# A change to a kernel

A Trainium2 kernel in raw Bass. Each change is traced through the code before it is run; then its result is given, and at the end why.

## The inputs

From the reference program:

~~~python
D_MODEL = 1024
BATCH = 1
SEQ = 512
DEPTH = 1
POOL_WIDTH = D_MODEL // 2
POOL_GROUPS = 4
POOL_GROUP_WIDTH = POOL_WIDTH // POOL_GROUPS
POOL_WINDOWS = (2, 4, 8, 16)
CONV_WIDTH = D_MODEL // 2
CONV_KERNEL = 31
N_BRANCHES = 2
IN_WIDTH = POOL_WIDTH + 2 * CONV_WIDTH + N_BRANCHES * D_MODEL
PEER_HEADS = 8
PEER_KEY_DIM = 256
PEER_HALF_DIM = PEER_KEY_DIM // 2
N_KEYS = 128
N_EXPERTS = N_KEYS * N_KEYS
PEER_TOPK_HALF = 16
PEER_TOPK = 16
PEER_CHUNK = 128
N_MOD = 6
EPS = 1e-6
HEAD_DIM = 64
N_DIFF_HEADS = (D_MODEL // 2) // (2 * HEAD_DIM)
N_DIL_HEADS = (D_MODEL // 2) // HEAD_DIM
DIFF_WIDTH = N_DIFF_HEADS * 2 * HEAD_DIM
DIL_WIDTH = N_DIL_HEADS * HEAD_DIM
MIX_WIDTH = DIFF_WIDTH + DIL_WIDTH
D_FF = 256 * ((8 * D_MODEL // 3 + 255) // 256)
DILATED_CONFIGS = ((128, 1), (512, 4), (2048, 16))
NUM_BUCKETS = 32
MAX_DISTANCE = 2048
N_BIAS_COLS = 2 * N_DIFF_HEADS + N_DIL_HEADS
Q_BLOCK = 128
_drawn_inputs = setup_inputs
def setup_inputs(seed=0):
    out = dict(first_inputs(seed))
    for name, value in second_inputs(seed + 1).items():
        if name != "x":
            out[name + "_2"] = value
    return out
def setup_inputs(seed=0):
    import zlib
    import numpy as np
    out = dict(_drawn_inputs(seed))
    spreads = {}
    factors = {'ada_b': 4.127,
     'norm1_g': 4.018,
     'b_in': 8.0,
     'pool_scale': 5.26,
     'dw_bias': 21.537,
     'conv_ln_g': 13.855,
     'conv_ln_b': 60.373,
     'norm2_g': 10.03,
     'lambda_q1_2': 2.762,
     'lambda_k2_2': 7.878,
     'ffn2_norm_2': 3.183}
    for name, (base, spread) in spreads.items():
        noise = np.random.default_rng([zlib.crc32(name.encode()), seed]).standard_normal(out[name].shape)
        drawn = base * np.exp(spread * noise) if base else spread * noise
        out[name] = __import__('jax').numpy.asarray(drawn.astype(out[name].dtype))
    for name, factor in factors.items():
        out[name] = (out[name] * factor).astype(out[name].dtype)
    return out
~~~

## The kernel

This version passes the check below. Parts that the changes do not touch are left out, as marked.

~~~python
import math
from contextlib import ExitStack
from itertools import cycle
import numpy as np
import concourse.bass as bass
from concourse import mybir
F32 = mybir.dt.float32
F32R = mybir.dt.float32r
U32 = mybir.dt.uint32
ALU = mybir.AluOpType
ACT = mybir.ActivationFunctionType
AX_X = mybir.AxisListType.X
P = 128
S = 512
D = 1024
KT = D // P
TT = S // P
POOL_WINDOWS = (2, 4, 8, 16)
PAD_POOL = 16
CONV_K = 31
PAD_CONV = CONV_K - 1
CW = 512
CT = CW // P
HEADS = 8
TOPK = 16
N_KEYS = 128
EXPERT_TILES = N_KEYS
DENSE = 384
DT = DENSE // P
SLOTS = HEADS * TOPK
D_FF = 256 * ((8 * D // 3 + 255) // 256)
FT = D_FF // P
DH = 64
DIFF_HEADS = 4
DIL_HEADS = 8
N_MAPS = 2 * DIFF_HEADS + DIL_HEADS
LAM0 = 0.8 - 0.6 * math.exp(-0.3 * 0)
EPS = 1e-6
NEG = -1.0e30
BIAS_L = 640
SLAB = 8
RAW_SLOTS = 6
SPLIT_SLOTS = 3
GELU_SLOTS = 4
UP_PER_HEAD = 5
KEPT_BACK = 68
BIAS_HEAD = 2
BIAS_PARTS = 8
BLOCKS_PER_GROUP = 2
GROUPS_PER_TILE = SLAB // BLOCKS_PER_GROUP
ACT_SLOTS = 4
ROWS = 6
UNITS_AHEAD = 4
QK_PAIRS = [(c, 4 + c) for c in range(4)] + [(8 + c, 12 + c) for c in range(4)]
COPY_LAG = 4
HOT_SLOTS = 3
G_TILES = 4
G_SLOTS = 3
CHUNK = 32
TOK4 = 4
GROUPS4 = DENSE // TOK4
ROUTE_OPS = 72
COLS = {}
# ... lines 64 to 70 left out
N_COLS = _n
class Lane:
    def __init__(self, engine):
        self.engine, self.seen = engine, {}
    def wait_ge(self, sem, value):
        if value > self.seen.get(sem.name, 0):
            self.seen[sem.name] = value
            self.engine.wait_ge(sem, value)
def build(nc, t):
    ctx = ExitStack()
    with ctx:
        program(nc, t, ctx)
def program(nc, t, ctx):
    def sb(name, shape, dt=F32, stack=ctx):
        return stack.enter_context(nc.sbuf_tensor(name, shape, dt))
    sm = {}
    def semaphores(names):
        for name in names.split():
            sm[name] = ctx.enter_context(nc.semaphore(name))
    semaphores("cols_in const_in x_in pool_w_in keys_in table_in att_in bias_out chunk_out0 chunk_out1 g_in0 g_in1 g_in2 out_done")
    semaphores(" ".join(f"gelu_kept{i}" for i in range(GELU_SLOTS)))
    semaphores(" ".join(f"gelu_in{i}" for i in range(GELU_SLOTS)))
# ... lines 93 to 97 left out
    semaphores("square square_add square_last norm_sum norm_root norm_inv scaled h_hi h_lo h_lo_pool")
    semaphores("pads p_out window mixed a_out sig_out glu tap0 tap1 tap2 tap3 conv_sum centered conv_sq conv_sqsum conv_root "
               "conv_inv pool_mm pool_scaled b_hi b_lo ln_y ln_sig ln_out gates merge_p merge_c merge_add m_hi m_lo x_mix")
    semaphores("q_out h_mm h_tok scores route soft_e soft gated sel_mm sel_t gate_tok hot_dve hot_mm staged")
# ... lines 102 to 104 left out
    banks = [ctx.enter_context(nc.psum_tensor(f"bank{i}", [P, S], F32)) for i in range(8)]
# ... lines 106 to 110 left out
    window_fix = sb("window_fix", [P, CT, PAD_POOL])
# ... lines 112 to 136 left out
    mixed = sb("mixed", [P, CT, S], stack=mix)
    pool_w = sb("pool_w", [P, CT, P], stack=mix)
    front = ExitStack()
    p_pad = sb("p_pad", [P, CT, PAD_POOL + S], stack=front)
    a_val = sb("a_val", [P, S], stack=front)
    glu = sb("glu", [P, CT, PAD_CONV + S], stack=front)
    pooled = sb("pooled", [P, 2, PAD_POOL + S], stack=front)
# ... lines 144 to 190 left out
    mult = sb("mult", [P, S], stack=att)
# ... lines 192 to 199 left out
    def col(name, k, w=1):
        base, width = COLS[name]
        assert k + w <= width
        return cols[:, base + k:base + k + w]
    def modc(part, k, w=1):
        return mod[:, part * KT + k:part * KT + k + w]
    stream, slab_of = [], {}
    def plan(name, slabs, key=None):
        for n in slabs:
            if key:
                slab_of[key, n] = sum(1 for s in stream if s[1])
            stream.append((t[name][n], key))
# ... lines 212 to 256 left out
    def done_slab(key, n):
        return sm["blocks"], end_of[slab_of[key, n]]
    def done_down(f, n):
        return sm["blocks"], end_of[slab_of[f"ffn_down{f}", 0] - 1] + FT * (n + 1)
    b_out_done = 16 * 2 * BIAS_PARTS
    chunks = DENSE // CHUNK
    def chunks_out(lane):
        lane.wait_ge(sm["chunk_out0"], 16 * chunks // 2)
        lane.wait_ge(sm["chunk_out1"], 16 * chunks // 2)
    def tensor_program():
# ... lines 267 to 269 left out
        def claim(turn, key, n, sem, value):
            b = next(turn)
            if b in emptied:
                pe.wait_ge(*emptied[b])
            emptied[b] = (sem, value)
            banks_of[key, n] = banks[b]
            return banks[b]
        def three(out, a_hi, a_lo, b_hi, b_lo, start, stop):
            te.matmul(out, a_hi, b_hi, start=start, stop=False)
            te.matmul(out, a_hi, b_lo, start=False, stop=False)
            te.matmul(out, a_lo, b_hi, start=False, stop=stop).then_inc(sm["blocks"], 1)
        def project(k, bank, a_hi, a_lo, tiles, ready, first=0, tokens=S):
            pe.wait_ge(*lo_event[k])
            for j, kt in enumerate(tiles):
                pe.wait_ge(*ready(kt))
                cut = slice((first + j) * P, (first + j + 1) * P)
                three(bank[:, 0:tokens], w_hi[:, k % SPLIT_SLOTS, cut], w_lo[:, k % SPLIT_SLOTS, cut], a_hi[:, kt, 0:tokens],
                      a_lo[:, kt, 0:tokens], j == 0, j == len(tiles) - 1)
        def project_both(k, bank_a, bank_b, a_hi, a_lo, ready):
            for kt in range(KT):
                pe.wait_ge(*ready(kt))
                for kk, bank in ((k, bank_a), (k + 1, bank_b)):
                    pe.wait_ge(*lo_event[kk])
                    cut = slice(kt * P, (kt + 1) * P)
                    three(bank[:], w_hi[:, kk % SPLIT_SLOTS, cut], w_lo[:, kk % SPLIT_SLOTS, cut], a_hi[:, kt, :], a_lo[:, kt, :],
                          kt == 0, kt == KT - 1)
        def ada_sum(part):
            bank = claim(turn, "ada", part, sm["mod"], part + 1)
            pe.wait_ge(sm["const_in"], 80)
            pe.wait_ge(sm["ada_step"], KT * (part + 1))
            for n in range(KT):
                a = te.matmul(bank[:, n:n + 1], ada_acc[:, part % 2, n * P:(n + 1) * P], ones[:, 0:1], start=True, stop=True)
            a.then_inc(sm["ada_sum"], 1)
        def norm_ones(n):
            bank = claim(turn, "norm", n, sm["norm_root"], n + 1)
            if n == 0:
                pe.wait_ge(sm["square_add"], KT - 1)
            else:
                pe.wait_ge(sm["square_last"], n)
            te.matmul(bank[:], ones[:], sq_sum[:], start=True, stop=True).then_inc(sm["norm_sum"], 1)
# ... lines 310 to 332 left out
        for c in range(CT):
            bank = claim(turn, "pool", c, sm["pool_scaled"], c + 1)
            pe.wait_ge(sm["mixed"], c + 1)
            te.matmul(bank[:], pool_w[:, c, :], mixed[:, c, :], start=True, stop=True).then_inc(sm["pool_mm"], 1)
        bank = claim(turn, "conv_sq", 0, sm["conv_root"], 1)
        for c in range(CT):
# ... lines 339 to 351 left out
        def up(b, turn):
            project(slab_of["up", b], claim(turn, "up", b, sm["gelu"], b + 1), h_hi, h_lo, range(KT), h_ready(KT), tokens=DENSE)
        def head_scores(h):
            pe.wait_ge(sm["keys_in"], 16)
            for half in range(2):
                bank = claim(side, "scores", 2 * h + half, sm["route"], ROUTE_OPS * h + 20 * (half + 1))
                pe.wait_ge(sm["q_out"], 2 * h + half + 1)
                for tt in range(TT):
                    a = te.matmul(bank[:, tt * P:(tt + 1) * P], q_t[:, h % 2, half, tt * P:(tt + 1) * P], keys[:, half, :],
                                  start=True, stop=True)
                a.then_inc(sm["scores"], 1)
        def last_tokens():
            pe.wait_ge(sm["h_tok"], 1)
            for half in range(2):
                bank = claim(main, "h_tok", half, sm["h_tok"], half + 2)
                for j in range(KT // 2):
                    kt = half * KT // 2 + j
                    te.matmul(bank[:, j * P:(j + 1) * P], h_hi[:, kt, DENSE:S], ident_r[:], start=True, stop=False)
                    a = te.matmul(bank[:, j * P:(j + 1) * P], h_lo[:, kt, DENSE:S], ident_r[:], start=False, stop=True)
                a.then_inc(sm["h_mm"], 1)
# ... lines 372 to 394 left out
        def up_blocks():
            for n in range(b, KEPT_BACK):
                k, bank = slab_of["up", n], claim(main, "up", n, sm["gelu"], n + 1)
                pe.wait_ge(*lo_event[k])
                for kt in range(KT):
                    cut = slice(kt * P, (kt + 1) * P)
                    three(bank[:, 0:DENSE], w_hi[:, k % SPLIT_SLOTS, cut], w_lo[:, k % SPLIT_SLOTS, cut], h_hi[:, kt, 0:DENSE],
                          h_lo[:, kt, 0:DENSE], kt == 0, kt == KT - 1)
                    yield
# ... lines 404 to 406 left out
        for n, src in enumerate((sel_s, sel_i[:, 0], sel_i[:, 1])):
# ... lines 408 to 470 left out
        def mixed_ready(kt):
            return (sm["h_lo_pool"], kt // 3 + 1) if kt % 3 == 2 else (sm["h_lo"], 3 * KT + kt - kt // 3 + 1)
        for half in range(2):
# ... lines 474 to 484 left out
        def project_queries_keys():
            for i, n in enumerate(n for pair in QK_PAIRS for n in pair):
                k, bank = slab_of["qk", n], claim(qk_banks, "qk", i, sm["qk_out"], i + 1)
                pe.wait_ge(*lo_event[k])
                for kt in range(KT):
                    cut = slice(kt * P, (kt + 1) * P)
                    three(bank[:], w_hi[:, k % SPLIT_SLOTS, cut], w_lo[:, k % SPLIT_SLOTS, cut], h_hi[:, kt, :], h_lo[:, kt, :],
                          kt == 0, kt == KT - 1)
                    yield
        qk_work, n_blocks = project_queries_keys(), 0
        def unit_scores(n):
            head, qt = units[n]
            width = (qt + 1) * P
            for mid in maps_of(head):
                qi, ki, off, _ = maps[mid]
                pe.wait_ge(sm["qk_out"], qk_place[qi] + 1)
                pe.wait_ge(sm["qk_out"], qk_place[ki] + 1)
                rows = slice(off, off + DH)
                bank = claim(score_banks, "score", map_place(n, mid), sm["biased"], map_place(n, mid) + 1)
                te.matmul(bank[:, 0:width], qk_t[rows, qi, width - P:width], qk_t[rows, ki, 0:width], start=True, stop=True).then_inc(
                    sm["score_mm"], 1)
        def unit_turn(n):
            head, qt = units[n]
            pe.wait_ge(sm["mapped"], n + 1)
            bank = claim(turn_banks, "turn", n, sm["turned"], n + 1)
            for kt in range(qt + 1):
                a = te.transpose(bank[:, kt * P:(kt + 1) * P], probs[:, n % UNITS_AHEAD, 0, kt * P:(kt + 1) * P], ident[:])
            a.then_inc(sm["turn_mm"], 1)
# ... lines 513 to 526 left out
        def sub_norms():
            for c in range(DIFF_HEADS):
                yield
                pe.wait_ge(sm["sub_sq"], c + 1)
                bank = claim(turn_banks, "sub", c, sm["sub_var"], c + 1)
                te.matmul(bank[:], ones[:], tmp[:, c, :], start=True, stop=True).then_inc(sm["sub_mm"], 1)
                yield
# ... lines 534 to 561 left out
    def scalar_program():
# ... lines 563 to 565 left out
        def ahead(u):
            while next_hi[0] < min(u + SPLIT_SLOTS, n_slabs):
                k = next_hi[0]
                next_hi[0] += 1
                i = raw_of[k]
                ac.wait_ge(sm[f"raw_in{i % RAW_SLOTS}"], 16 * (i // RAW_SLOTS + 1))
                if k >= SPLIT_SLOTS:
                    ac.wait_ge(sm["blocks"], end_of[k - SPLIT_SLOTS])
                se.copy(w_hi[:, k % SPLIT_SLOTS, :], raw[:, i % RAW_SLOTS, :]).then_inc(sm["w_hi"], 1)
        def square(n, k):
            if k == 0:
                ac.wait_ge(sm["norm_sum"], n)
                se.activation(sq_sum[:], x[:, 0, :], ACT.Square).then_inc(sm["square"], 1)
            else:
                ring(n, k)
                se.activation(sq[:, k % 2, :], x[:, k, :], ACT.Square).then_inc(sm["square"], 1)
        def ring(n, k):
            if n == 0:
                if k > 2:
                    ac.wait_ge(sm["square_add"], k - 2)
            else:
                before = KT - 1 + (n - 1) * (KT - 2)
                if k > 2:
                    ac.wait_ge(sm["square_add"], before + k - 2)
                else:
                    ac.wait_ge(sm["square_add"], before)
                    ac.wait_ge(sm["square_last"], n - 1)
        def norm_root(n, out):
            ac.wait_ge(sm["norm_sum"], n + 1)
            se.activation(out[:], banks_of["norm", n][:], ACT.Sqrt, scale=1.0 / D, bias=eps[:]).then_inc(sm["norm_root"], 1)
        se.dma_start(cols[:], t["cols"]).then_inc(sm["cols_in"], 16)
        for dst, name in ((ones, "ones"), (ident, "ident"), (window_fix, "window_fix"), (iota128, "iota128"), (iota16, "iota16")):
            se.dma_start(dst[:], t[name]).then_inc(sm["const_in"], 16)
        ac.wait_ge(sm["cols_in"], 16)
        se.activation(c_act[:], col("c", 0, 8), ACT.Sigmoid).then_inc(sm["c_sig"], 1)
        se.dma_start(x[:], t["x"]).then_inc(sm["x_in"], 16)
        ac.wait_ge(sm["x_in"], 16)
        for k in range(KT):
            square(0, k)
        ac.wait_ge(sm["pads"], 1)
        norm_root(0, rstd)
        ahead(0)
# ... lines 608 to 612 left out
        for c in range(CT):
            ahead(slab_of["in", c])
            ac.wait_ge(*done_slab("in", c))
            se.activation(p_pad[:, c, PAD_POOL:], banks_of["p", c][:], ACT.Identity, bias=col("b_in", c)).then_inc(sm["p_out"], 1)
        for c in range(CT):
            ahead(slab_of["in", 4 + 2 * c])
# ... lines 619 to 662 left out
        def gelu_out(b):
            s = b % GELU_SLOTS
            if GELU_SLOTS <= b < KEPT_BACK + GELU_SLOTS:
                ac.wait_ge(sm[f"gelu_kept{s}"], 16 * (b // GELU_SLOTS))
            if b >= KEPT_BACK + GELU_SLOTS:
                ac.wait_ge(sm["act_lo"], b - KEPT_BACK - GELU_SLOTS + 1)
            ac.wait_ge(*done_slab("up", b))
            se.activation(gelu[:, s, :], banks_of["up", b][:, 0:DENSE], ACT.Gelu_apprx_tanh).then_inc(sm["gelu"], 1)
            if b < KEPT_BACK:
                ac.wait_ge(sm["gelu"], b + 1)
                se.dma_start(t["gelu_scratch"][b], gelu[:, s, :]).then_inc(sm[f"gelu_kept{s}"], 16)
        def q_out(n):
            ahead(slab_of["query", n])
            if n >= 4:
                ac.wait_ge(sm["scores"], 2 * (n // 2 - 1))
            ac.wait_ge(*done_slab("query", n))
            se.copy(q_t[:, n // 2 % 2, n % 2, :], banks_of["query", n][:]).then_inc(sm["q_out"], 1)
        def bias_rows(part):
            kind, q = divmod(part, BIAS_PARTS)
            some = slice(q * P // BIAS_PARTS, (q + 1) * P // BIAS_PARTS)
            ac.wait_ge(sm["bias_row"], 4)
            se.dma_start(b_dram[some, kind * 8:kind * 8 + 8, :].rearrange("q m x -> m q x"),
                         by_dist[:, kind * BIAS_L:(kind + 1) * BIAS_L].unsqueeze(1).to_broadcast([DIL_HEADS, P // BIAS_PARTS, BIAS_L])).then_inc(
                             sm["bias_out"], 16)
        ac.wait_ge(sm["const_in"], 80)
        se.copy(ident_r[:], ident[:]).then_inc(sm["h_tok"], 1)
        q_out(0)
        q_out(1)
        for half in range(2):
# ... lines 692 to 726 left out
        def stage_out(g):
            t0 = g * TOK4
            o, half, turn = t0 % CHUNK, t0 // CHUNK % 2, t0 // CHUNK // 2
            ac.wait_ge(sm["hot_mm"], g + 1)
            if turn:
                ac.wait_ge(sm[f"chunk_out{half}"], 16 * turn)
            se.copy(stage_all[:, half, :, o:o + TOK4].rearrange("p b t -> p t b"),
                    banks_of["hot", g][:].rearrange("p (t b) -> p t b", t=TOK4)).then_inc(sm["staged"], 1)
            if o + TOK4 == CHUNK:
                ac.wait_ge(sm["staged"], g + 1)
                se.dma_start(g_dram[t0 // CHUNK], stage_all[:, half]).then_inc(sm[f"chunk_out{half}"], 16)
# ... lines 738 to 747 left out
        def act_half(i, s):
            ac.wait_ge(sm["weighed"], i + 1)
            if i >= ACT_SLOTS:
                ac.wait_ge(*done_slab("down", tile_order[i - ACT_SLOTS]))
            se.copy(act_hi[:, i % ACT_SLOTS, :], gelu[:, s, :]).then_inc(sm["act_hi"], 1)
        def gelu_back(i):
            b, s = tile_order[i], gelu_slot(i)
            ac.wait_ge(sm["act_lo"], i - GELU_SLOTS + 1)
            ac.wait_ge(sm[f"gelu_kept{s}"], 16 * (b // GELU_SLOTS + 1))
            se.dma_start(gelu[:, s, :], t["gelu_scratch"][b]).then_inc(sm[f"gelu_in{s}"], 16)
        def act_and_back(i):
            act_half(i, gelu_slot(i))
            after = i + GELU_SLOTS - 1
            if after < EXPERT_TILES and tile_order[after] < KEPT_BACK:
                gelu_back(after)
# ... lines 763 to 823 left out
        for half in range(2):
# ... lines 825 to 831 left out
        def head_out(head):
            if head < DIFF_HEADS:
                ac.wait_ge(sm["value_mm"], head + 1)
                se.copy(qk_t[:, head, :], banks_of["o", head][:]).then_inc(sm["o_out"], 1)
            elif (head - DIFF_HEADS) % 2:
                pair = (head - DIFF_HEADS) // 2
                ac.wait_ge(sm["value_mm"], head + 1)
                se.copy(qk_t[:, 8 + pair, :], banks_of["o", DIFF_HEADS + pair][:]).then_inc(sm["o_out"], 1)
        def sub_step(i):
            if i < 2 * DIFF_HEADS and i % 2 == 0:
                c = i // 2
                ac.wait_ge(sm["o_out"], c + 1)
                se.activation(tmp[:, c, :], qk_t[:, c, :], ACT.Square).then_inc(sm["sub_sq"], 1)
            if i == 2 * DIFF_HEADS:
                ac.wait_ge(sm["sub_var"], DIFF_HEADS)
                se.activation(qk_t[:, DIFF_HEADS:2 * DIFF_HEADS, :], qk_t[:, DIFF_HEADS:2 * DIFF_HEADS, :], ACT.Sqrt).then_inc(sm["sub_root"], 1)
        def o_half(i):
            c = O_ORDER[i]
            if c < DIFF_HEADS:
                ac.wait_ge(sm["sub_out"], c + 1)
                src = qk_t[:, c, :]
            else:
                ac.wait_ge(sm["o_out"], c + 1)
                src = qk_t[:, 4 + c, :]
            ac.wait_ge(*done_slab("qk", qk_order[-1]))
            se.copy(h_hi[:, c, :], src).then_inc(sm["o_hi"], 1)
        for n in range(len(units) + UNITS_AHEAD):
            if n >= UNITS_AHEAD:
# ... lines 860 to 875 left out
            if n < len(units):
                while n_blocks < blocks_before(n):
                    if n_blocks % KT == 0 and n_blocks:
                        i = n_blocks // KT - 1
# ... lines 880 to 906 left out
    def vector_program():
        ve = nc.vector
        v = Lane(ve)
        next_raw, n_ada_done = [0], [0]
        def ada_step(i):
# ... lines 912 to 916 left out
            if k == 0:
                if part > 1:
                    v.wait_ge(sm["ada_sum"], part - 1)
                ve.tensor_scalar(acc, w, c, None, ALU.mult).then_inc(sm["ada_step"], 1)
            else:
                v.wait_ge(sm["ada_step"], KT * part + k)
                ve.scalar_tensor_tensor(acc, w, c, acc, ALU.mult, ALU.add).then_inc(sm["ada_step"], 1)
        def ahead(u):
            while next_raw[0] < len(stream) and (next_raw[0] not in w_of or w_of[next_raw[0]] < u + SPLIT_SLOTS):
                i = next_raw[0]
                next_raw[0] += 1
                if i not in w_of:
                    ada_step(i)
                elif w_of[i] not in on_pool:
                    k = w_of[i]
                    v.wait_ge(sm["w_hi"], k + 1)
                    ve.tensor_tensor(w_lo[:, k % SPLIT_SLOTS, :], raw[:, i % RAW_SLOTS, :], w_hi[:, k % SPLIT_SLOTS, :].bitcast(F32),
                                     ALU.subtract).then_inc(sm["w_lo_dve"], 1)
        def ada_only(n):
            while n_ada_done[0] < n:
                ada_step(next_raw[0])
                next_raw[0] += 1
        def modulate(part):
            v.wait_ge(sm["ada_sum"], part + 1)
            ve.tensor_tensor(mod[:, part * KT:(part + 1) * KT], banks_of["ada", part][:, 0:KT], col("ada_b", part * KT, KT),
                             ALU.add).then_inc(sm["mod"], 1)
        def invert(n, out):
            v.wait_ge(sm["norm_root"], n + 1)
            ve.reciprocal(out[:], out[:]).then_inc(sm["norm_inv"], 1)
        def last_square(n):
            v.wait_ge(sm["square"], KT * (n + 1))
            v.wait_ge(sm["square_add"], KT - 1 + (KT - 2) * n)
            ve.tensor_tensor(sq_sum[:], sq_sum[:], sq[:, (KT - 1) % 2, :], ALU.add).then_inc(sm["square_last"], 1)
        def normed(j, gain, shift, pool_part):
            def scale(k):
                if k >= 4:
                    v.wait_ge(sm["h_lo"], h_lo_before[j] + rest_of(k - 4))
                    if pool_part:
                        v.wait_ge(sm["h_lo_pool"], len([i for i in range(k - 3) if i % 3 == 2]))
                ve.scalar_tensor_tensor(tmp[:, k % 4, :], x[:, k, :], gain(k), rstd[:], ALU.mult, ALU.mult).then_inc(sm["scaled"], 1)
            rest_of = lambda k: len([i for i in range(k + 1) if not (pool_part and i % 3 == 2)])
            scale(0)
            for k in range(KT):
                if k + 1 < KT:
                    scale(k + 1)
                if pool_part and k % 3 == 2:
                    continue
                v.wait_ge(sm["h_hi"], h_hi_before[j] + k + 1)
                if shift is None:
                    ve.tensor_tensor(h_lo[:, k, :], tmp[:, k % 4, :], h_hi[:, k, :].bitcast(F32), ALU.subtract).then_inc(sm["h_lo"], 1)
                else:
                    ve.scalar_tensor_tensor(h_lo[:, k, :], tmp[:, k % 4, :], shift(k), h_hi[:, k, :].bitcast(F32), ALU.add,
                                            ALU.subtract).then_inc(sm["h_lo"], 1)
        v.wait_ge(sm["c_sig"], 1)
        ve.tensor_tensor(c_act[:], c_act[:], col("c", 0, 8), ALU.mult).then_inc(sm["c_act"], 1)
        ada_only(8)
        modulate(0)
        ada_only(14)
        invert(0, rstd)
        ada_only(16)
        modulate(1)
        ahead(0)
        v.wait_ge(sm["mod"], 2)
        ve.scalar_tensor_tensor(gain1[:], modc(1, 0, KT), 1.0, col("norm1_g", 0, KT), ALU.add, ALU.mult).then_inc(sm["gains"], 1)
        v.wait_ge(sm["gains"], 1)
        v.wait_ge(sm["norm_inv"], 1)
        v.wait_ge(sm["x_in"], 16)
        normed(0, lambda k: gain1[:, k:k + 1], lambda k: modc(0, k), False)
        def taps():
            for pair in ((0, 1), (2, 3)):
                for j in range(CONV_K):
                    for c in pair:
                        tap, src, acc = col("dw_kernel", c * CONV_K + j), glu[:, c, j:j + S], conv[:, c, :]
                        if j == 0:
                            v.wait_ge(sm["glu"], c + 1)
                            v.wait_ge(sm["pads"], 3)
                            ve.tensor_scalar(acc, src, tap, col("dw_bias", c), ALU.mult, ALU.add).then_inc(sm[f"tap{c}"], 1)
                        else:
                            v.wait_ge(sm[f"tap{c}"], j)
                            ve.scalar_tensor_tensor(acc, src, tap, acc, ALU.mult, ALU.add).then_inc(sm[f"tap{c}"], 1)
                    yield
        tap_work = taps()
        for c in range(CT):
            ahead(slab_of["in", c])
        for c in range(CT):
            for half in range(2):
                ahead(slab_of["in", 4 + 2 * c + half])
                if half:
                    v.wait_ge(sm["sig_out"], c + 1)
                    ve.tensor_tensor(glu[:, c, PAD_CONV:], a_val[:], tmp[:, c % 2, :], ALU.mult).then_inc(sm["glu"], 1)
                if c > 1:
                    for _ in range(3):
                        next(tap_work, None)
        for n in range(2 * KT):
            ahead(slab_of["in", 12 + n])
            if n == 3:
                modulate(2)
            if n == 14:
                modulate(3)
            for _ in range(3):
                next(tap_work, None)
        for _ in tap_work:
            pass
        v.wait_ge(sm["conv_sum"], 1)
        for c in range(CT):
            ve.scalar_tensor_tensor(conv[:, c, :], banks_of["conv_sum", 0][:], -1.0 / CW, conv[:, c, :], ALU.mult, ALU.add).then_inc(
                sm["centered"], 1)
        def pool_rest(c):
            v.wait_ge(sm["b_hi"], c + 1)
            ve.tensor_tensor(b_lo[:, c, :], tmp[:, c, :], b_hi[:, c, :].bitcast(F32), ALU.subtract).then_inc(sm["b_lo"], 1)
        for c in range(CT):
            v.wait_ge(sm["pool_mm"], c + 1)
            ve.tensor_scalar(tmp[:, c, :], banks_of["pool", c][:], col("pool_scale", c), None, ALU.mult).then_inc(sm["pool_scaled"], 1)
            if c:
                pool_rest(c - 1)
        pool_rest(CT - 1)
        v.wait_ge(sm["conv_root"], 1)
        ve.reciprocal(rstd[:], rstd[:]).then_inc(sm["conv_inv"], 1)
        v.wait_ge(sm["conv_inv"], 1)
        for c in range(CT):
            v.wait_ge(sm["conv_sq"], c + 1)
            ve.scalar_tensor_tensor(conv[:, c, :], conv[:, c, :], col("conv_ln_g", c), rstd[:], ALU.mult, ALU.mult).then_inc(sm["ln_y"], 1)
        def ln_rest(c):
            v.wait_ge(sm["b_hi"], CT + c + 1)
            ve.tensor_tensor(b_lo[:, CT + c, :], tmp[:, c, :], b_hi[:, CT + c, :].bitcast(F32), ALU.subtract).then_inc(sm["b_lo"], 1)
        for c in range(CT):
            v.wait_ge(sm["ln_sig"], c + 1)
            ve.scalar_tensor_tensor(tmp[:, c, :], conv[:, c, :], col("conv_ln_b", c), tmp[:, c, :], ALU.add, ALU.mult).then_inc(sm["ln_out"], 1)
            if c:
                ln_rest(c - 1)
        ln_rest(CT - 1)
        def merged_rest(n):
            v.wait_ge(sm["m_hi"], n + 1)
            ve.tensor_tensor(h_lo[:, n, :], tmp[:, n % 2 * 2, :], h_hi[:, n, :].bitcast(F32), ALU.subtract).then_inc(sm["m_lo"], 1)
        for n in range(KT):
            ahead(slab_of["merge", n])
# ... lines 1053 to 1066 left out
        for n in range(KT):
# ... lines 1068 to 1071 left out
            v.wait_ge(*done_slab("out", n))
            ve.scalar_tensor_tensor(x[:, n, :], banks_of["out", n][:], modc(2, n), x[:, n, :], ALU.mult, ALU.add).then_inc(sm["x_mix"], 1)
        last_square(1)
        v.wait_ge(sm["mod"], 5)
        ve.scalar_tensor_tensor(gain2[:], modc(4, 0, KT), 1.0, col("norm2_g", 0, KT), ALU.add, ALU.mult).then_inc(sm["gains"], 1)
        invert(1, rstd)
        v.wait_ge(sm["gains"], 2)
# ... lines 1079 to 1098 left out
        for h in range(HEADS):
# ... lines 1100 to 1109 left out
            two = top[:, :, 1, :].unsqueeze(2).to_broadcast([P, TT, TOPK, TOPK])
            ve.tensor_tensor(cand[:], one, two, ALU.add).then_inc(sm["route"], 1)
            n_route[0] += 2
            v.wait_ge(sm["route"], base + 2)
# ... lines 1114 to 1121 left out
            v.wait_ge(sm["route"], base + 3)
            v.wait_ge(sm["const_in"], 80)
            iota_b = iota16[:].unsqueeze(1).unsqueeze(1).to_broadcast([P, TT, TOPK, TOPK])
            hits = [cand[:], rest[:].rearrange("p t (a b) -> p t a b", a=TOPK)]
# ... lines 1126 to 1132 left out
            for half in range(2):
                v.wait_ge(sm["route"], base + 6 + half)
                ve.tensor_reduce(sel_i[:, half, :, h, :], hits[half], AX_X, ALU.add).then_inc(sm["route"], 1)
            v.wait_ge(sm["route"], base + 9)
            ve.scalar_tensor_tensor(row_idx[:, h * TOPK:(h + 1) * TOPK], sel_i[:, 0, DT, h, :], float(P), sel_i[:, 1, DT, h, :], ALU.mult,
                                    ALU.add).then_inc(sm["route"], 1)
            n_route[0] += 10
        assert n_route[0] == ROUTE_OPS * HEADS
# ... lines 1141 to 1143 left out
        v.wait_ge(sm["route"], n_route[0])
        ve.tensor_tensor(e_, values, best, ALU.subtract).then_inc(sm["soft_e"], 1)
        v.wait_ge(sm["soft"], 1)
        ve.tensor_reduce(soft[:], e_, AX_X, ALU.add).then_inc(sm["soft_e"], 1)
        v.wait_ge(sm["soft_e"], 2)
        ve.reciprocal(soft[:], soft[:]).then_inc(sm["soft_e"], 1)
# ... lines 1150 to 1164 left out
        def weigh(i):
            s, n = gelu_slot(i), i // G_TILES
            src = gelu[:, s, :].rearrange("p (c t) -> p c t", t=CHUNK)
            if tile_order[i] >= KEPT_BACK:
                v.wait_ge(sm["gelu"], tile_order[i] + 1)
            else:
                v.wait_ge(sm[f"gelu_in{s}"], 16 * (tile_order[i] // GELU_SLOTS + 1))
            v.wait_ge(sm[f"g_in{n % G_SLOTS}"], 16 * (n // G_SLOTS + 1))
            ve.tensor_tensor(src, src, g_tile[:, n % G_SLOTS, :, i % G_TILES, :], ALU.mult).then_inc(sm["weighed"], 1)
        def act_rest(i):
            v.wait_ge(sm["act_hi"], i + 1)
            ve.tensor_tensor(act_lo[:, i % ACT_SLOTS, :], gelu[:, gelu_slot(i), :], act_hi[:, i % ACT_SLOTS, :].bitcast(F32),
                             ALU.subtract).then_inc(sm["act_lo"], 1)
        def row(e):
            kind, h, j = row_order[e]
# ... lines 1180 to 1191 left out
            if n == 0:
                ve.tensor_scalar(y_tok[:], s, dots[:, 0:1], None, ALU.mult).then_inc(sm["row_used"], 1)
            else:
                v.wait_ge(sm["row_used"], e)
                ve.scalar_tensor_tensor(y_tok[:], s, dots[:, n:n + 1], y_tok[:], ALU.mult, ALU.add).then_inc(sm["row_used"], 1)
        ve.tensor_tensor(gain_f[:], col("final_g", 0, KT), col("ffn1_norm_2", 0, KT), ALU.mult).then_inc(sm["gain_f"], 1)
        while_up = list(range(UP_PER_HEAD * HEADS + GROUPS4 // GROUPS_PER_TILE + 1, KEPT_BACK + 1))
# ... lines 1199 to 1220 left out
        def scaled_rest(j, dt, gain):
            v.wait_ge(sm["h_hi"], h_hi_before[j] + dt + 1)
            ve.scalar_tensor_tensor(h_lo[:, dt, :], x[:, dt, :], gain, h_hi[:, dt, :].bitcast(F32), ALU.mult, ALU.subtract).then_inc(sm["h_lo"], 1)
        for dt in range(KT):
            v.wait_ge(sm["y_turn"], dt + 1)
            ve.scalar_tensor_tensor(x[:, dt, :], banks_of["y_turn", dt][:], modc(5, dt), x[:, dt, :], ALU.mult, ALU.add).then_inc(sm["x_peer"], 1)
            if dt:
                scaled_rest(2, dt - 1, gain_f[:, dt - 1:dt])
        last_square(2)
        scaled_rest(2, KT - 1, gain_f[:, KT - 1:KT])
        def norm_in_place(name):
            for k in range(KT):
                ve.scalar_tensor_tensor(x[:, k, :], x[:, k, :], col(name, k), rstd[:], ALU.mult, ALU.mult).then_inc(
                    sm["x_norm" if name == "final_g" else "x_out"], 1)
        def swiglu(f):
            def both(n):
# ... lines 1237 to 1247 left out
                v.wait_ge(sm["f_hi"], event)
                ve.tensor_tensor(f_lo[:, n, :], s, f_hi[:, n, :].bitcast(F32), ALU.subtract).then_inc(sm["f_lo"], 1)
            waiting = []
            for n in range(FT):
# ... lines 1252 to 1271 left out
            for n in range(KT):
                ahead(slab_of[f"ffn_down{f}", 0] + FT * (n + 1) // SLAB - 1)
                v.wait_ge(*done_down(f, n))
                ve.scalar_tensor_tensor(x[:, n, :], banks_of["ffn_down", KT * f + n][:], 0.5, x[:, n, :], ALU.mult, ALU.add).then_inc(sm["x_ffn"], 1)
            last_square(4 if f == 0 else 6)
        swiglu(0)
        invert(4, rstd)
        v.wait_ge(sm["norm_inv"], 5)
        normed(3, lambda k: col("mix_norm_2", k), None, True)
        v.wait_ge(sm["att_in"], 32)
        ve.tensor_tensor(lam_in[:, 0:2, :], lam_in[:, 0:2, :], lam_in[:, 2:4, :], ALU.mult).then_inc(sm["lam"], 1)
        v.wait_ge(sm["lam"], 1)
        ve.tensor_reduce(lam[:, 0:2], lam_in[:, 0:2, :], AX_X, ALU.add).then_inc(sm["lam"], 1)
        v.wait_ge(sm["lam_exp"], 1)
        ve.tensor_tensor(lam[:, 4:5], lam[:, 2:3], lam[:, 3:4], ALU.subtract).then_inc(sm["lam"], 1)
        v.wait_ge(sm["lam"], 3)
        ve.tensor_scalar(lam[:, 5:6], lam[:, 4:5], LAM0, None, ALU.add).then_inc(sm["lam"], 1)
        ve.tensor_scalar(subln[:], col("subln_gain_2", 0), 1.0 - LAM0, None, ALU.mult).then_inc(sm["lam"], 1)
        v.wait_ge(sm["lam"], 5)
        for k in range(8):
            ahead(slab_of["value", 16 + k])
        def unit_bias(n):
# ... lines 1294 to 1297 left out
            for mid in maps_of(head):
# ... lines 1299 to 1302 left out
                ve.tensor_tensor_reduce(out=out, in0=banks_of["score", e][:, 0:width], in1=bias[:, bc % 4, S - width:S], scale=DH ** -0.5,
                                        scalar=-3.0e38, op0=ALU.add, op1=ALU.max, accum_out=stat[:, k:k + 1]).then_inc(sm["biased"], 1)
                v.wait_ge(sm["biased"], e + 1)
                ve.tensor_scalar(stat[:, k:k + 1], stat[:, k:k + 1], -1.0, None, ALU.mult).then_inc(sm["neg_max"], 1)
        n_weigh = [0]
        def unit_weights(n):
# ... lines 1309 to 1312 left out
            sums = [stat[:, 2 * (mid * TT + qt) + 1:2 * (mid * TT + qt) + 2] for mid in mids]
            for m, mid in enumerate(mids):
                v.wait_ge(sm["prob"], map_place(n, mid) + 1)
                if mid >= 2 * DIFF_HEADS:
                    ve.tensor_tensor_reduce(out=w[m], in0=w[m], in1=mult[:, S - width:S], scale=1.0, scalar=0.0, op0=ALU.mult,
                                            op1=ALU.add, accum_out=sums[m]).then_inc(sm["lam"], 1)
                    n_weigh[0] += 1
                    v.wait_ge(sm["lam"], 5 + n_weigh[0])
# ... lines 1321 to 1323 left out
            if head < DIFF_HEADS:
                ve.tensor_tensor(sums[1], sums[1], lam[:, 5:6], ALU.mult).then_inc(sm["lam"], 1)
                ve.tensor_scalar(w[0], w[0], sums[0], None, ALU.mult).then_inc(sm["lam"], 1)
                n_weigh[0] += 2
                v.wait_ge(sm["lam"], 5 + n_weigh[0])
                ve.scalar_tensor_tensor(w[0], w[1], sums[1], w[0], ALU.mult, ALU.subtract, reverse1=True).then_inc(sm["mapped"], 1)
            else:
                ve.tensor_scalar(w[0], w[0], sums[0], None, ALU.mult).then_inc(sm["mapped"], 1)
        def sub_step(i):
            if 2 <= i <= 8 and i % 2 == 0:
                c = i // 2 - 1
                v.wait_ge(sm["sub_mm"], c + 1)
                ve.tensor_scalar(qk_t[:, DIFF_HEADS + c, :], banks_of["sub", c][:], 1.0 / P, EPS, ALU.mult, ALU.add).then_inc(sm["sub_var"], 1)
            if 10 <= i < 18:
                c = (i - 10) // 2
# ... lines 1339 to 1346 left out
        for n in range(len(units) + UNITS_AHEAD):
            if n >= UNITS_AHEAD and units[n - UNITS_AHEAD][0] > DIFF_HEADS:
                sub_step(next(subs, 99))
            if n < len(units):
                while n_blocks < blocks_before(n):
                    if n_blocks % KT == 0 and n_blocks // KT < len(qk_order):
                        ahead(slab_of["qk", qk_order[n_blocks // KT]])
                    n_blocks += 1
                unit_bias(n)
            if 1 <= n <= len(units):
                unit_weights(n - 1)
        v.wait_ge(sm["o_hi"], KT)
        ve.tensor_tensor(h_lo[:, O_ORDER[-1], :], qk_t[:, 4 + O_ORDER[-1], :], h_hi[:, O_ORDER[-1], :].bitcast(F32),
                         ALU.subtract).then_inc(sm["o_lo"], 1)
        for n in range(KT):
            ahead(slab_of["out2", n])
            v.wait_ge(*done_slab("out2", n))
            ve.tensor_tensor(x[:, n, :], banks_of["out2", n][:], x[:, n, :], ALU.add).then_inc(sm["x_att"], 1)
        last_square(5)
        for k in range(KT):
            scaled_rest(4, k, col("ffn2_norm_2", k))
        swiglu(1)
        invert(6, rstd)
        v.wait_ge(sm["norm_inv"], 7)
        norm_in_place("final_norm_2")
    def pool_program():
        ge = nc.gpsimd
        po = Lane(ge)
        next_lo = [k for k in range(n_slabs) if k in on_pool]
        def ahead(u):
            while next_lo and next_lo[0] < u + SPLIT_SLOTS:
                k = next_lo.pop(0)
                po.wait_ge(sm["w_hi"], k + 1)
                ge.tensor_tensor(w_lo[:, k % SPLIT_SLOTS, :], raw[:, raw_of[k] % RAW_SLOTS, :], w_hi[:, k % SPLIT_SLOTS, :].bitcast(F32),
                                 ALU.subtract).then_inc(sm["w_lo_pool"], 1)
        def add_squares(n):
            before = 0 if n == 0 else KT - 1 + (KT - 2) * (n - 1)
            for k in range(1, KT if n == 0 else KT - 1):
                po.wait_ge(sm["square"], KT * n + k + 1)
                po.wait_ge(sm["square_add"], before + k - 1)
                ge.tensor_tensor(sq_sum[:], sq_sum[:], sq[:, k % 2, :], ALU.add).then_inc(sm["square_add"], 1)
        ge.memset(eps[:], EPS).then_inc(sm["pads"], 1)
        add_squares(0)
        ge.memset(p_pad[:, :, 0:PAD_POOL], 0.0).then_inc(sm["pads"], 1)
        ge.memset(glu[:, :, 0:PAD_CONV], 0.0).then_inc(sm["pads"], 1)
        n_window = 0
        po.wait_ge(sm["pads"], 2)
        for c, w in enumerate(POOL_WINDOWS):
            po.wait_ge(sm["p_out"], c + 1)
            src, shift, lv, lo_col = p_pad[:, c, :], 1, 0, 0
            while shift < w:
                lo_col += shift
                dst = pooled[:, lv % 2, :]
                po.wait_ge(sm["window"], n_window)
                ge.tensor_tensor(dst[:, lo_col:], src[:, lo_col:], src[:, lo_col - shift:PAD_POOL + S - shift], ALU.add).then_inc(sm["window"], 1)
                n_window += 1
                src, shift, lv = dst, shift * 2, lv + 1
            body = mixed[:, c, :]
            po.wait_ge(sm["window"], n_window)
            ge.tensor_scalar(body, src[:, PAD_POOL:], 1.0 / w, None, ALU.mult).then_inc(sm["window"], 1)
            po.wait_ge(sm["const_in"], 80)
            po.wait_ge(sm["window"], n_window + 1)
            ge.tensor_tensor(body[:, 0:PAD_POOL], body[:, 0:PAD_POOL], window_fix[:, c, :], ALU.mult).then_inc(sm["window"], 1)
            n_window += 2
            po.wait_ge(sm["window"], n_window)
            ge.tensor_tensor(body, body, p_pad[:, c, PAD_POOL:], ALU.subtract).then_inc(sm["mixed"], 1)
        for n in range(KT):
            po.wait_ge(sm["merge_p"], n + 1)
            po.wait_ge(sm["merge_c"], n + 1)
            ge.tensor_tensor(tmp[:, n % 2 * 2, :], tmp[:, n % 2 * 2, :], tmp[:, n % 2 * 2 + 1, :], ALU.add).then_inc(sm["merge_add"], 1)
        add_squares(1)
        rows_expert = {"u": t["expert_u_rows"], "v": t["expert_v"].rearrange("b p d -> (b p) d")}
        def gather(e):
            kind, h, j = row_order[e]
            n = h * TOPK + j
            po.wait_ge(sm["route"], ROUTE_OPS * (h + 1))
            if e >= ROWS:
                po.wait_ge(sm["row_used"], e - ROWS + 1)
            ge.indirect_dma_start(rows[:, e % ROWS, :], None, rows_expert[kind], bass.IndirectOffsetOnAxis(row_idx[:, n:n + 1], 0)).then_inc(
                sm[f"row_in{e % ROWS}"], 16)
        b = 0
        for h in range(HEADS):
            if h + 1 < HEADS:
                ahead(slab_of["query", 2 * h + 2])
                ahead(slab_of["query", 2 * h + 3])
            for _ in range(UP_PER_HEAD):
                ahead(slab_of["up", b])
                b += 1
        for e in range(2 * SLOTS):
            gather(e)
        add_squares(2)
        add_squares(3)
        add_squares(4)
        ge_bias = [0]
        def load_bias(m):
            skew = bass.AP(b_dram.tensor, m * BIAS_L + P - 1, [[N_MAPS * BIAS_L - 1, P], [1, S]])
            ge.dma_start(bias[:, m % 4, :], skew).then_inc(sm[f"bias_in{m % 4}"], 16)
        po.wait_ge(sm["bias_out"], b_out_done)
        attention_place_free(po)
        for m in range(4):
            load_bias(m)
        for i, k in enumerate((2, 5)):
            po.wait_ge(sm["h_hi"], h_hi_before[2 + 1] + k + 1)
            ge.tensor_tensor(h_lo[:, k, :], tmp[:, k % 4, :], h_hi[:, k, :].bitcast(F32), ALU.subtract).then_inc(sm["h_lo_pool"], 1)
        given = 0
        for n in range(len(units) + UNITS_AHEAD):
            if n >= O_FROM and given < len(O_ORDER) - 1:
                c = O_ORDER[given]
                given += 1
                po.wait_ge(sm["o_hi"], given)
                src = qk_t[:, c, :] if c < DIFF_HEADS else qk_t[:, 4 + c, :]
                ge.tensor_tensor(h_lo[:, c, :], src, h_hi[:, c, :].bitcast(F32), ALU.subtract).then_inc(sm["o_lo_pool"], 1)
            if n < len(units) and units[n][1] == TT - 1:
                for mid in maps_of(units[n][0]):
                    m = maps[mid][3] + 4
                    if m < N_MAPS:
                        po.wait_ge(sm["biased"], map_place(n, mid) + 1)
                        load_bias(m)
        add_squares(5)
# ... lines 1466 to 1468 left out
        def load(i):
            if i >= RAW_SLOTS:
                sp.wait_ge(*raw_free[i - RAW_SLOTS])
            nc.sync.dma_start(raw[:, i % RAW_SLOTS, :], stream[i][0]).then_inc(sm[f"raw_in{i % RAW_SLOTS}"], 16)
        def load_g(n):
            if n >= G_SLOTS:
                sp.wait_ge(sm["weighed"], G_TILES * (n - G_SLOTS + 1))
            b0 = tile_order[n * G_TILES]
            nc.sync.dma_start(g_tile[:, n % G_SLOTS].rearrange("p c b t -> p c (b t)"),
                              g_dram[:, :, b0:b0 + G_TILES, :].rearrange("c p b t -> p c (b t)")).then_inc(sm[f"g_in{n % G_SLOTS}"], 16)
# ... lines 1479 to 1505 left out
    for h in range(HEADS):
        if h + 1 < HEADS:
            row_order += [("u", h + 1, j) for j in range(TOPK)]
        row_order += [("v", h, j) for j in range(TOPK)]
    row_number = {r: e for e, r in enumerate(row_order)}
    rows_at, e, due = [], 0, 0.0
    for i in range(EXPERT_TILES):
# ... lines 1513 to 1521 left out
    def gelu_slot(i):
        return tile_order[i] % GELU_SLOTS
    first_kept = EXPERT_TILES - KEPT_BACK
    act_at = [[i] if i < first_kept - 1 else [i, i + 1] if i == first_kept - 1 else [i + 1] if i + 1 < EXPERT_TILES else []
              for i in range(EXPERT_TILES)]
    down_at = {raw_of[slab_of["down", b]]: i for i, b in enumerate(tile_order)}
    h_hi_before = [0, KT, 2 * KT, 3 * KT, 4 * KT]
    h_lo_before = [0, KT, None, 3 * KT]
    units = [(head, qt) for head in range(DIFF_HEADS + DIL_HEADS) for qt in range(TT)]
    maps = [(c, 4 + c, DH * m, 2 * c + m) for c in range(DIFF_HEADS) for m in range(2)]
    maps += [(8 + h // 2, 12 + h // 2, DH * (h % 2), 8 + h) for h in range(DIL_HEADS)]
    qk_place = {n: i for i, n in enumerate(n for pair in QK_PAIRS for n in pair)}
    def maps_of(head):
        return [2 * head, 2 * head + 1] if head < DIFF_HEADS else [DIFF_HEADS + head]
# ... lines 1536 to 1539 left out
    def map_place(n, mid):
        return place[n, mid]
    def blocks_before(n):
        head, qt = units[n]
        pair, share = (head, qt / TT) if head < DIFF_HEADS else divmod(head + DIFF_HEADS + qt / TT, 2)
        if head >= DIFF_HEADS:
            pair, share = int(pair), share / 2
        return min(len(QK_PAIRS) * 2 * KT + 1, int((pair + 1 + share) * 2 * KT) + 1)
    O_ORDER = (4, 0, 5, 1, 2, 3, 6, 7)
    O_FROM = min(n for n in range(len(units)) if blocks_before(n) > len(QK_PAIRS) * 2 * KT)
    o_event = {c: (sm["o_lo_pool"], i + 1) for i, c in enumerate(O_ORDER[:-1])} | {O_ORDER[-1]: (sm["o_lo"], 1)}
    banks_of = {}
    def ffn_place_free(lane, f):
        if f == 0:
            lane.wait_ge(sm["x_peer"], KT)
        else:
            lane.wait_ge(*done_slab("out2", KT - 1))
    def attention_place_free(lane):
        lane.wait_ge(*done_down(0, KT - 1))
# ... lines 1559 to 1564 left out
def slabs(w):
    k, n = w.shape
    b = w.reshape(k // P, P, n // P, P).transpose(2, 0, 1, 3).reshape(-1, SLAB, P, P)
    return np.ascontiguousarray(b.transpose(0, 2, 1, 3).reshape(-1, P, SLAB * P))
def wide_slabs(w):
    b = w.reshape(w.shape[0] // (2 * P), 2, P, w.shape[1])
    return np.ascontiguousarray(b.transpose(0, 2, 1, 3).reshape(-1, P, SLAB * P))
def columns(v):
    return v.reshape(-1, P).T
def bucket_of(dist):
    n = np.maximum(dist, 0)
    nf = np.maximum(n, 1).astype(np.float32)
    large = 16 + (np.log(nf / 16) / math.log(2048 / 16) * 16).astype(np.int32)
    return np.where(n < 16, n, np.minimum(large, 31))
def windows_of(dist):
    n = sum(((dist >= 0) & (dist % r == 0) & (dist <= w)).astype(np.int32) for w, r in ((128, 1), (512, 4), (2048, 16)))
    return n
# ... lines 1582 to 1637 left out
def kernel(**inputs):
# ... lines 1639 to 1642 left out
    t = {n: nc.dram_tensor(n + "_dram", v.shape, F32, kind="ExternalInput").ap() for n, v in arrays.items()}
    t["out"] = nc.dram_tensor("out_dram", (P, KT, S), F32, kind="ExternalOutput").ap()
    t["g_scratch"] = nc.dram_tensor("g_scratch", (DENSE // CHUNK, P, EXPERT_TILES, CHUNK), F32, kind="Internal").ap()
    t["gelu_scratch"] = nc.dram_tensor("gelu_scratch", (KEPT_BACK, P, DENSE), F32, kind="Internal").ap()
    t["bias_scratch"] = nc.dram_tensor("bias_scratch", (P, N_MAPS, BIAS_L), F32, kind="Internal").ap()
# ... lines 1648 to 1652 left out
~~~

## The check

Each version is built for the chip and then run in the instruction-level simulator with its race detector on. The run must end, and the outputs must be finite and agree with the reference within bounds. A version can fail by a data race, a semaphore race, a deadlock, NaN or inf, wrong values, a read of memory that it has not written, or a refusal by the build. The simulator fills memory that was never written with NaN and refuses most reads of bytes that still belong to an earlier tile.

## Change 1, to the kernel above

~~~diff
--- before.py
+++ after.py
@@ -995,12 +995,35 @@
                             v.wait_ge(sm[f"tap{c}"], j)
                             ve.scalar_tensor_tensor(acc, src, tap, acc, ALU.mult, ALU.add).then_inc(sm[f"tap{c}"], 1)
                     yield
+        n_window = [0]
+        def window_mean(c):
+            v.wait_ge(sm["pads"], 2)
+            v.wait_ge(sm["p_out"], c + 1)
+            if c:
+                v.wait_ge(sm["mixed"], c)
+            w, src, shift, lv, lo_col = POOL_WINDOWS[c], p_pad[:, c, :], 1, 0, 0
+            while shift < w:
+                lo_col += shift
+                dst = pooled[:, lv % 2, :]
+                v.wait_ge(sm["window"], n_window[0])
+                ve.tensor_tensor(dst[:, lo_col:], src[:, lo_col:], src[:, lo_col - shift:PAD_POOL + S - shift], ALU.add).then_inc(sm["window"], 1)
+                n_window[0] += 1
+                src, shift, lv = dst, shift * 2, lv + 1
+            v.wait_ge(sm["const_in"], 80)
+            v.wait_ge(sm["window"], n_window[0])
+            ve.tensor_tensor(src[:, PAD_POOL:2 * PAD_POOL], src[:, PAD_POOL:2 * PAD_POOL], window_fix[:, c, :], ALU.mult).then_inc(sm["window"], 1)
+            n_window[0] += 1
+            v.wait_ge(sm["window"], n_window[0])
+            ve.scalar_tensor_tensor(mixed[:, c, :], src[:, PAD_POOL:], 1.0 / w, p_pad[:, c, PAD_POOL:], ALU.mult, ALU.subtract).then_inc(
+                sm["mixed"], 1)
         tap_work = taps()
         for c in range(CT):
             ahead(slab_of["in", c])
         for c in range(CT):
             for half in range(2):
                 ahead(slab_of["in", 4 + 2 * c + half])
+                if not half:
+                    window_mean(c)
                 if half:
                     v.wait_ge(sm["sig_out"], c + 1)
                     ve.tensor_tensor(glu[:, c, PAD_CONV:], a_val[:], tmp[:, c % 2, :], ALU.mult).then_inc(sm["glu"], 1)
@@ -1389,27 +1412,6 @@
         add_squares(0)
         ge.memset(p_pad[:, :, 0:PAD_POOL], 0.0).then_inc(sm["pads"], 1)
         ge.memset(glu[:, :, 0:PAD_CONV], 0.0).then_inc(sm["pads"], 1)
-        n_window = 0
-        po.wait_ge(sm["pads"], 2)
-        for c, w in enumerate(POOL_WINDOWS):
-            po.wait_ge(sm["p_out"], c + 1)
-            src, shift, lv, lo_col = p_pad[:, c, :], 1, 0, 0
-            while shift < w:
-                lo_col += shift
-                dst = pooled[:, lv % 2, :]
-                po.wait_ge(sm["window"], n_window)
-                ge.tensor_tensor(dst[:, lo_col:], src[:, lo_col:], src[:, lo_col - shift:PAD_POOL + S - shift], ALU.add).then_inc(sm["window"], 1)
-                n_window += 1
-                src, shift, lv = dst, shift * 2, lv + 1
-            body = mixed[:, c, :]
-            po.wait_ge(sm["window"], n_window)
-            ge.tensor_scalar(body, src[:, PAD_POOL:], 1.0 / w, None, ALU.mult).then_inc(sm["window"], 1)
-            po.wait_ge(sm["const_in"], 80)
-            po.wait_ge(sm["window"], n_window + 1)
-            ge.tensor_tensor(body[:, 0:PAD_POOL], body[:, 0:PAD_POOL], window_fix[:, c, :], ALU.mult).then_inc(sm["window"], 1)
-            n_window += 2
-            po.wait_ge(sm["window"], n_window)
-            ge.tensor_tensor(body, body, p_pad[:, c, PAD_POOL:], ALU.subtract).then_inc(sm["mixed"], 1)
         for n in range(KT):
             po.wait_ge(sm["merge_p"], n + 1)
             po.wait_ge(sm["merge_c"], n + 1)
~~~

### Trace

**Step 1. The hunks.**
- Hunk 1 adds `n_window` and `window_mean(c)` to `vector_program`. It touches `p_pad`, `pooled`, `mixed`, `window_fix` and the semaphores `pads`, `p_out`, `mixed`, `window`, `const_in`.
- The same hunk calls `window_mean(c)` in the gating loop when `half` is 0, after `ahead(slab_of["in", 4 + 2 * c])`.
- Hunk 2 deletes the matching loop from `pool_program`, with its waits on `pads`, `p_out`, `window` and `const_in`. No PSUM bank changes.

**Step 2. Names and legality.** `p_pad`, `pooled`, `mixed` and `window_fix` are SBUF tensors of the enclosing `program`, and `POOL_WINDOWS` is a module name. `n_window` was used in `pool_program` only inside the deleted text, as far as its printed lines show. Every operand is fp32 in SBUF starting at partition 0, so two SBUF inputs share a quadrant, which the Trainium skill's VectorE page asks of one instruction. `scalar_tensor_tensor` with the immediate `1.0 / w` has the form used elsewhere on this engine. Nothing here gives the build a reason to refuse.

**Step 3. Slices by hand.** The width is PAD_POOL + S = 528.
- c=0, w=2: lo_col=1, output 1:528, second source 0:527, both 527 wide. `src` becomes `pooled[:, 0]`.
- c=1, w=4: the second level has shift 2, lo_col 3, reads 3:528 and 1:526, 525 wide. The first level wrote from column 1.
- c=3, w=16: lo_col runs 1, 3, 7, 15. The lower reads begin at 0, 1, 3, 7, and the preceding levels wrote from 1, 3, 7 (the first reads `p_pad`). The last level writes from 15, and the final read begins at 16.

Does any read reach an unwritten column of `pooled`? Each lower start equals the previous lo_col, so none does. `p_pad` columns 0:16 come from the memset behind `pads` 2, and 16:528 from `p_out` c+1.

**Step 4. Arithmetic.** The old code took `src / w`, multiplied its first 16 columns by `window_fix`, and subtracted `p_pad`. The new code multiplies `src[:, 16:32]` by `window_fix[:, c, :]`, both [128, 16], then computes `src[:, 16:528] * (1/w) - p_pad[:, c, 16:528]`. The products agree apart from rounding, and 1/w is a power of two. Does the in-place multiply damage `p_pad`? Even for w=2 one trip of the loop runs, so `src` is `pooled` by then.

**Step 5. Same-engine dependencies.** The VectorE page warns that back-to-back operations do not make a read after write safe, so each one needs a wait.
- c=0: the add raises `window` to 1; `v.wait_ge(sm["window"], 1)`; the multiply raises it to 2; wait 2; the final operation raises `mixed` to 1.
- c=1: waits `mixed` 1 before overwriting `pooled[:, 0]`, so the last read of it has finished. The first level waits `window` 2 (already seen), the second waits 3, the multiply waits 4, the final operation waits 5.
- c=2: starts at 5; levels make 6, 7, 8. Level 2 rewrites `pooled[:, 0]` after waiting 7, which marks level 1's read of it as complete. The multiply makes 9.
- c=3: starts at 9; levels 10 to 13, multiply 14. Level 3 rewrites `pooled[:, 1]` after 12, which covers level 2's read.

All increments of `window` now come from the vector queue, total 14 where they were 18. Printed waits on `window` are only these, so no printed consumer expects 18. The omitted lines cannot be checked for one.

**Step 6. `pads`.** GpSimd raises it to 1 (`eps`), 2 (`p_pad`) and 3 (`glu`). Could `pads` 2 be met by the `eps` and `glu` memsets while some Q7 core still writes `p_pad`? The GPSIMD page says an instruction completes when all eight cores are done, but also that a core may start the next instruction early. Each core serves its share in sequence, so the `glu` memset finishing on all cores implies the `p_pad` memset finished on each of them. The two increments are in one queue, and the second to arrive is preceded by the `p_pad` share of every core. The scalar wait on `pads` 1 and the tap wait on 3 rest on the same producer. Between `eps` and `p_pad` lies `add_squares(0)`, whose waits need only `square` events issued before `norm_root(0, rstd)`.

**Step 7. Deadlock.** Vector now waits on `p_out` in front of `glu`. Scalar issues all four `p_out` copies before its first `ahead(slab_of["in", 4 + 2 * c])`. Each needs `done_slab("in", c)`, whose w_lo parts vector has emitted by the end of the `ahead(slab_of["in", c])` loop, before any window. If slab numbers follow the "in" order, vector's own `ahead` of slab 4 already waits for the w_hi of slab 6, which scalar issues after all `p_out` copies; the new wait then costs nothing. Does a `p_out` need anything vector issues later than `window_mean(0)`? It needs blocks of slabs 0 to 3, with both halves emitted already, so no cycle forms. `const_in` 80 comes from scalar's early DMAs. `mixed` c is raised by vector's earlier instruction.

For c=3, the mean still precedes `glu` 4 and the last taps. PE consumes `mixed` in `te.matmul(bank[:], pool_w[:, c, :], mixed[:, c, :]...)` after `pe.wait_ge(sm["mixed"], c + 1)`, and no step of `window_mean` waits on PE beyond `p_out`.

**Step 8. Waits lost with the deleted block.** GpSimd goes from the `glu` memset straight to `po.wait_ge(sm["merge_p"], n + 1)`. Did a later GpSimd access lean on the removed waits? Its next writes, to `tmp`, are gated by `merge_p` and `merge_c`, and `add_squares(1)` by `square`. The former `const_in` wait protected only `window_fix`, now covered on vector.

Does any later tenant of the `front` bytes lose order against reads of `p_pad` or `pooled`? The later allocations are in omitted lines. Any tenant ordered after `pool_mm` through `mixed` keeps that path. `mixed` was raised last per c before and still is.

**Step 9. Neighbours.** The inserted work sits between w_lo subtractions and the `glu` product. It writes neither `a_val`, `tmp` nor `w_lo`. Scalar merely waits longer for `glu`. The taps between use `conv` and `glu`, disjoint from the new buffers.

**Step 10. Forecast.** No fault was found. The riskiest new access is the rewrite of `pooled[:, 0]` by the next channel, closed by `v.wait_ge(sm["mixed"], c)`. The remaining doubt is an unseen wait on `window` or an unseen tenant of `front`. The version is expected to pass.

Verdict before the run: it passes the check (chance of passing: 91 in 100).

### Result

The version passed the check. It also gave the right result on a Trainium2 chip.

## Why change 1 passed

A near version failed with a data race:

~~~text
RaceCondition: Single-core race (core 0)
WRITE(pooled) without proper synchronization with prior op READ(pooled) which is DVE instruction #52, but this WRITE is only synchronized with DVE instructions through #51.
Prior Instruction I-16544 : DVE TensorScalarPtr wait:S[window]>=2 out=[dt.float32@mixed_set:[[2048, 128], [1, 512]]] in=[dt.float32@pooled_set+16:[[1056, 128], [1, 512]], 0.5, dt.float32@p_pad_set+16:[[2112, 128], [1, 512]]] op0=AluOpType.mult reverse0=False op1=AluOpType.subtract reverse1=False apply_transpose=False is_tensor_scalar_addr=False is_scalar_tensor_tensor=True is_tensor_tensor_scan=False negate_second_output=False  update:S[mixed]++1
[cut]
~~~

From that version to this one:

~~~diff
--- before.py
+++ after.py
@@ -1000,4 +1000,6 @@
             v.wait_ge(sm["pads"], 2)
             v.wait_ge(sm["p_out"], c + 1)
+            if c:
+                v.wait_ge(sm["mixed"], c)
             w, src, shift, lv, lo_col = POOL_WINDOWS[c], p_pad[:, c, :], 1, 0, 0
             while shift < w:
~~~

The place most easily broken is the handover between channels. The last operation of `window_mean(c)` reads `pooled` and raises `mixed`, not `window`, so the next channel's first wait on `window` cannot cover that read.

For c=0 the add makes `window` 1, the multiply 2, and the final read of `pooled[:, 0]` raises `mixed` to 1. For c=1 the first add overwrites `pooled[:, 0]`; its `v.wait_ge(sm["window"], n_window[0])` asks for 2, already seen. The line that orders the write is `if c: v.wait_ge(sm["mixed"], c)`.

The near version lacks exactly those two lines. Its message names the prior read: a DVE instruction with `wait:S[window]>=2`, factor 0.5 and update `S[mixed]++1`, which is the c=0 final operation, #52. The write is "only synchronized with DVE instructions through #51". The message cuts off before naming the write; it is likely the c=1 first add.

The deciding rule, that a same-engine overwrite must be synchronized with the prior read, comes from the message. The VectorE page states the related read-after-write case. The old GpSimd loop raised `window` three times for c=0, and its final operation read `mixed` and `p_pad`, so its last read of `pooled` was already covered by `window`.

The trace in hindsight. The forecast was right. Step 5 decided it, with "waits `mixed` 1 before overwriting `pooled[:, 0]`"; its counts recompute to 14 new against 18 old increments of `window`.

Step 6 is false in saying the waits of `add_squares(0)` "need only `square` events": each trip after the first also waits on `square_add`, which the loop itself raises, so the conclusion stands.

Step 7 rested on slab numbering and the left-out `on_pool`; step 8 on omitted allocations. The result settles, for the simulator, the doubts about an unseen wait on `window` and an unseen tenant of `front`; the chip run separately gave the right result.

To carry over. When a loop moves to VectorE and its last read of a reused buffer signals a different semaphore from the other steps, check that a wait or an explicit drain before the next trip's first overwrite covers that read, as a wait on that semaphore does.
